# A change to a kernel

A Trainium2 kernel in raw Bass. Each change is traced through the code before it is run; then its result is given, and at the end why.

## The inputs

From the reference program:

~~~python
D_MODEL = 1024
BATCH = 1
SEQ = 128
DEPTH = 2
DEC_BATCH = 1
DEC_SEQ = 128
PAST_LEN = 128
GRID_W = 64
EPS = 1e-6
MIN_GATE = 1e-30
ROPE_BASE = 10000.0
Q_BLOCK = 128
H_DA = 8
DA_QK = 32
DA_V = 64
H_RET = 4
RET_DK = 64
RET_DV = 64
RET_CHUNK = 64
H_HG = 4
HG_DK = 64
HG_DV = 64
HG_CHUNK = 16
D_DA_QK = H_DA * 2 * DA_QK
D_DA_V = H_DA * DA_V
D_RET_QK = H_RET * RET_DK
D_RET_V = H_RET * RET_DV
D_HG_K = H_HG * HG_DK
D_HG_V = H_HG * HG_DV
IN_SPLITS = (D_DA_QK, D_DA_QK, D_DA_V,
             D_RET_QK, D_RET_QK, D_RET_V, D_RET_V,
             D_HG_K, D_HG_K, D_HG_K, D_HG_V, D_HG_V)
D_IN = 2 * D_DA_QK + D_DA_V + 2 * D_RET_QK + 2 * D_RET_V + 3 * D_HG_K + 2 * D_HG_V
D_MIX = D_DA_V + D_RET_V + D_HG_V
N_EXPERTS = 16
N_GROUPS = 4
EXPERTS_PER_GROUP = 4
TOP_K = 2
D_EXPERT = 512
MASKED_SCORE = -2.0
kernel_name = "hybrid_diffusion_prefix_step"
~~~

The reference program's inputs, by name, type and shape:

~~~text
x_prompt: float32 [1, 128, 1024]
x_sample: float32 [1, 128, 1024]
cache_k: float32 [1, 2, 128, 8, 2, 32]
cache_v: float32 [1, 2, 128, 8, 64]
state_ret: float32 [1, 2, 2, 4, 64, 64]
state_hgrn: float32 [1, 2, 2, 4, 64, 64]
c: float32 [1, 1024]
c_ctx: float32 [1024]
w_in: float32 [2, 1024, 3840]
w_out: float32 [2, 1024, 1024]
w_ada: float32 [2, 1024, 6144]
b_ada: float32 [2, 6144]
norm_mix: float32 [2, 1024]
norm_ffn: float32 [2, 1024]
da_qnorm: float32 [2, 32]
da_knorm: float32 [2, 32]
da_lambda: float32 [2, 4, 32]
da_subln: float32 [2, 64]
ret_decay: float32 [2, 2, 4]
ret_norm: float32 [2, 64]
hg_lb: float32 [2, 256]
hg_norm: float32 [2, 64]
w_router: float32 [1024, 16]
router_bias: float32 [16]
w_gate: float32 [2, 16, 1024, 512]
w_up: float32 [2, 16, 1024, 512]
w_down: float32 [2, 16, 512, 1024]
~~~

## The kernel

This version passes the check below. Parts that the changes do not touch are left out, as marked.

~~~python
import itertools
import math
from contextlib import ExitStack
import numpy as np
import concourse.bass as bass
from concourse import mybir
from concourse.alu_op_type import AluOpType as ALU
P = 128
D = 1024
KC = D // P
L = 2
NG = 2
D_IN = 3840
NH, DQ, DV = 8, 32, 64
HR, DR = 4, 64
NE, DE = 16, 512
KE = DE // P
# ... lines 18 to 23 stand in the diff
FAR = 1024.0
IN_BLOCKS = (("f", 2816, 512), ("q", 2560, 256), ("a", 0, 512), ("b", 512, 512),
             ("i", 3328, 512), ("v", 1024, 512), ("s", 2048, 512), ("r", 1536, 512))
ADA_BEHIND = ((2, 3, 3, 3, 3, 2, 3, 2), (1, 2, 2, 3, 2, 2, 2, 1))
T_Q, T_K, T_V, T_RV, T_RG, T_GI, T_GG = 0, 512, 1024, 1536, 1792, 2048, 2304
T_OF = {"a": T_Q, "b": T_K, "v": T_V, "s": T_RV, "i": T_GI}
N_TOK = 2560
LN_LOW = 2.0 ** -60
GRID_W = 64
def host_constants():
    t = np.arange(P)
    c = {}
    c["ident"] = np.eye(P)
# ... lines 37 to 43 left out
    c["masks"] = np.concatenate(masks, 1)
    u, i = t[:, None], t[None, :]
    c["tri"] = np.concatenate([u <= i, u >= i, u > i, u < i], 1)
    c["dist"] = np.stack([np.maximum(i - u, 0), np.maximum(u - i, 0)], 1).reshape(P, -1)
    c["inpos"] = np.concatenate([i + 1, P - i], 1) * np.ones((P, 1))
    c["endpos"] = np.stack([P - 1 - t, t], 1)
    at = [(32 * (2 * a + h), g) for h in range(2) for a in range(2) for g in range(NG)]
    c["pickm"] = np.stack([t == row + g for row, g in at], 1)
    at = [(32 * j, g) for j in range(4) for g in range(NG)]
    c["pickg"] = np.stack([(t == row + g) | (t == row + NG) for row, g in at], 1)
    rows = P // GRID_W
    inv = 10000.0 ** (-np.arange(DQ // 4) / (DQ // 4))
    ang = np.concatenate([np.repeat(np.arange(rows), GRID_W)[:, None] * inv, np.tile(np.arange(GRID_W), rows)[:, None] * inv], -1)
    c["cos"] = np.repeat(np.cos(ang), 2, axis=1)
    sn = np.sin(ang)
    c["sin"] = np.stack([-sn, sn], -1).reshape(P, DQ)
    c["slot"] = np.tile(np.arange(SLOTS)[None], (P, 1))
    c["rank4"] = np.tile(np.arange(4, 0, -1)[None], (P, 1))
    c["rank16"] = np.tile(np.arange(NE, 0, -1)[None], (P, 1))
    li = [0.8 - 0.6 * math.exp(-0.3 * l) for l in range(L)]
    c["lami"] = np.tile(np.array([[a, 1.0 - a] for a in li]).reshape(1, -1), (P, 1))
    return {k: np.ascontiguousarray(v, dtype=np.float32) for k, v in c.items()}
class Ledger:
# ... lines 67 to 78 left out
    def value(self, sem, where, n, cum, turn):
# ... lines 80 to 82 left out
        l = L if where == "end" else int(where[1])
        v = n + t("start") + sum(t(f"L{i}") for i in range(l)) + sum(t(f"A{i}") for i in range(l))
        if where[0] in "TA":
            v += t(f"L{l}")
# ... lines 87 to 90 left out
TURNS = NE // 2
SECTIONS = [f"{w}{l}" for l in range(L) for w in "LTA"] + ["end"]
class Counts:
# ... lines 94 to 99 left out
    def find(self, label, l=None):
        l = self.l if l is None else l
        for w in ((f"T{l}", self.led.turn), f"L{l}", f"A{l}", "start", "end"):
# ... lines 103 to 106 left out
    def before(self, sem, l=None):
        return self.value(sem, f"L{self.l if l is None else l}", 0)
# ... lines 109 to 135 left out
    def loads(self, s):
# ... lines 137 to 141 left out
def build(nc, io, known, final=False):
    f32 = mybir.dt.float32
# ... lines 144 to 147 left out
    ap = io["ap"]
    v = nc.vector
    with ExitStack() as ctx:
        sems = {}
        def S(name):
            if name not in sems:
                sems[name] = ctx.enter_context(nc.semaphore(name))
            return sems[name]
        def sb(name, *shape):
            return ctx.enter_context(nc.sbuf_tensor(name, [P, *shape], f32))
        ps = ctx.enter_context(nc.psum_tensor("ps", [P, 8, BLK], f32))
        ring = sb("ring", RING, KH, BLK)
        x = sb("x", NG, D)
        proj = sb("proj", NG, N_TOK)
        xs = sb("xs", NG, D)
# ... lines 163 to 179 stand in the diff
        sq, t1, nsq = sb("sq", D), sb("t1", D), sb("nsq", BLK)
        xy = sb("xy", 2, HR, NG * P)
        X, Y = xy[:, 0], xy[:, 1]
        F = sb("F", HR, NG * P)
        A = sb("A", NG, HR, P)
        e2 = sb("e2", 2, BLK)
        tots = e2[:].rearrange("p a n -> p (a n)")
        kd = sb("kd", 2, HR, 2 * DR)
        qT, kTs, cT = sb("qT", NG, 4, P), sb("kT", 4, P), sb("cT", 4, 2, P)
        eP = sb("eP", 2, 4 * BLK)
        wT = sb("wT", 2, 2 * BLK)
        rqT, rkT = sb("rqT", 2, NG * P), sb("rkT", 2, NG * P)
        rqi = sb("rqi", 2, HR // 2, P)
        rA = sb("rA", NG, HR, P)
        stout = sb("stout", 2, HR, DR)
        gt, seatno = sb("gt", NG, NE), sb("seatno", NG, NE)
        need = sb("need", 8)
        roundsf = sb("roundsf", L + 1)
        roundsi = ctx.enter_context(nc.sbuf_tensor("roundsi", [P, L + 1], mybir.dt.int32))
        rt = sb("rt", 14, NG, NE)
        pf = proj[:].rearrange("p g n -> p (g n)")
        ge, gs, act = (pf[:, i * BLK:(i + 1) * BLK] for i in range(3))
        actT = pf[:, 3 * BLK:4 * BLK].rearrange("p (k s) -> p k s", k=KE)
        xT = pf[:, 4 * BLK:6 * BLK].rearrange("p (k s) -> p k s", k=KC)
        ys = pf[:, 6 * BLK:8 * BLK].rearrange("p (h n) -> p h n", h=2)
        seat, seatG, seatT = (pf[:, 4 * D + i * NG * P:4 * D + (i + 1) * NG * P].rearrange("p (g s) -> p g s", g=NG) for i in range(3))
        rows = xs[:].rearrange("p g (k q) -> p g k q", k=KC)
        gbuf1 = xy[:].rearrange("p a h t -> p a (h t)")
        gbuf2 = eP[:].rearrange("p a n -> p (a n)")[:, 0:NG * D].rearrange("p (g n) -> p g n", g=NG)
        swish_of = {"gg": sq[:, 0:BLK].rearrange("p (g n) -> p g n", g=NG), "rg": sq[:, BLK:D].rearrange("p (g n) -> p g n", g=NG)}
        zero = e2[:, 0, 0:BLK // 2]
        zeros = zero.bitcast(mybir.dt.bfloat16)
# ... lines 212 to 226 left out
        w_in = ap["w_in"].rearrange("l (p k) n -> p l k n", k=KC)
        w_ada = ap["w_ada"].rearrange("l (p k) (v n) -> p l k v n", k=KC, n=D)
        w_out = ap["w_out"].rearrange("l (p k) n -> p l k n", k=KC)
# ... lines 230 to 233 left out
        w_gate = ap["w_gate"].rearrange("l e (p k) f -> p (l e) k f", k=KC)
        w_up = ap["w_up"].rearrange("l e (p k) f -> p (l e) k f", k=KC)
        w_down = ap["w_down"].rearrange("l e (p k) d -> p (l e) k d", k=KE)
        block = ctx.enter_context(nc.Block())
        def one(i):
            return slice(i, i + 1)
        def count_of_rounds(e, i):
            e.sem_inc(S("rounds_seen"), 1)
            return e.value_load(roundsi[0:1, one(i)], min_val=0, max_val=4 * L)
        @block.sync
        def _(sp):
# ... lines 245 to 258 left out
            def load_ada(l, what, k):
                wide = lambda s: ring[:, s:s + 1].rearrange("p o k n -> p o (k n)").rearrange("p o (v n) -> p o v n", v=2)
                a, b = ADA[what]
                load(wide, w_ada[:, one(l), k, a:b + 1:b - a])
            for l in range(L):
                c.l = l
                led.where = f"L{l}"
# ... lines 266 to 269 left out
                for (name, col, n), behind in zip(IN_BLOCKS, ADA_BEHIND[l]):
                    for r in range(2):
                        load(lambda s: ring[:, s:s + 1, :, 0:n], w_in[:, one(l), KH * r:KH * (r + 1), col:col + n])
# ... lines 273 to 276 left out
                for i in range(4):
                    for r in range(2):
                        load(lambda s: ring[:, s:s + 1, :, 0:256], w_out[:, one(l), KH * r:KH * (r + 1), i * 256:(i + 1) * 256])
                until = sp.alloc_register(f"rounds_until{l}")
                with sp.Fori(c.cum[l], until) as r:
                    c.t = r
                    led.where = f"T{l}"
                    for t in range(TURNS):
                        led.turn = t
                        for w in (w_gate, w_up):
                            for half in range(2):
                                for e in range(2):
                                    load(lambda s: ring[:, s:s + 1], w[:, one(l * NE + t * 2 + e), KH * half:KH * (half + 1)])
                        for half in range(2):
                            for e in range(2):
                                load(lambda s: ring[:, s:s + 1].rearrange("p o k n -> p o (k n)").rearrange("p o (k n) -> p o k n", k=KE // 2),
                                     w_down[:, one(l * NE + t * 2 + e), KE // 2 * half:KE // 2 * (half + 1), :])
                    led.where = "rounds"
                    sp.wait_ge(S("rounds"), l + 2)
                    sp.reg_load(until, roundsi[0:1, one(l + 1)])
# ... lines 297 to 299 left out
        def _(pe):
# ... lines 301 to 310 left out
            def slot():
                s = n_slots[0] % RING
                n_slots[0] += 1
                pe.wait_ge(S(f"slot{s}_loaded"), c.loads(s))
# ... lines 315 to 329 left out
                    last = nc.tensor.transpose(ps[:, b, i * P:(i + 1) * P], src, C["ident"][:])
# ... lines 331 to 336 left out
            def transposed(stage, rows):
                for g in range(NG):
                    pe.wait_ge(c.of(rows, g), c.at(rows, g))
# ... lines 340 to 368 left out
            for l in range(L):
# ... lines 370 to 381 left out
                if l == 0:
                    for step in EARLY[0:5]:
                        ada_step(*step)
                    pe.wait_ge(c.of("begin_dma"), c.at("begin_dma"))
# ... lines 386 to 520 left out
                def ret_scores(g):
                    for hl in range(2):
                        pe.wait_ge(S(f"bank{4 + 2 * g + hl}_free"), c.claim(4 + 2 * g + hl))
                    pe.wait_ge(c.of("projS", "r", 0), c.at("projS", "r", 0))
                    pe.wait_ge(c.of("projS", "r", 1), c.at("projS", "r", 1))
                    for hp in range(2):
                        for hl in range(2):
                            q = slice(64 * hl, 64 * hl + 64)
                            last = mm(ps[:, 4 + 2 * g + hl, hp * P:(hp + 1) * P], rkT[q, hp, tok(g)], rqT[q, hp, tok(g)], start=True, stop=True)
                            if hp:
                                last.then_inc(c.fills(4 + 2 * g + hl, "rS", g, hl), 1)
# ... lines 532 to 588 left out
                pe.wait_ge(c.of("later_dma"), c.at("later_dma"))
# ... lines 590 to 666 left out
                with pe.Fori(c.cum[l], c.cum[l + 1]) as r:
                    c.t = r
                    led.where = f"T{l}"
                    for t in range(TURNS):
                        led.turn = t
                        pe.wait_ge(c.of("seat", 0), c.at("seat", 0))
                        for half in range(2):
                            pe.wait_ge(S(f"bank{half}_free"), c.claim(half))
                            for k in range(KH):
                                for g in range(NG):
                                    last = mm(ps[:, half, k * P:(k + 1) * P], rows[:, g, KH * half + k, :], seat[:, g, :], start=(g == 0), stop=(g == 1))
                            last.then_inc(c.fills(half, "xT", half), 1)
                        for i in range(2):
                            pe.wait_ge(S(f"bank{2 + i}_free"), c.claim(2 + i))
                            for half in range(2):
                                pair = [slot(), slot()]
                                pe.wait_ge(c.of("xTs", half), c.at("xTs", half))
                                for k in range(KH):
                                    for e, s in enumerate(pair):
# ... lines 686 to 699 left out
                        for half in range(2):
                            pair = [slot(), slot()]
                            rows_of = [ring[:, s].rearrange("p k n -> p (k n)").rearrange("p (k n) -> p k n", k=KE // 2) for s in pair]
                            for h in range(2):
                                for k in range(KE // 2):
                                    for e, s in enumerate(pair):
                                        kk = KE // 2 * half + k
                                        last = mm(ps[64 * e:64 * e + 64, 2 + h, :], actT[:, kk, 64 * e:64 * e + 64], rows_of[e][:, k, h * BLK:(h + 1) * BLK], start=(kk == 0), stop=(kk == KE - 1), skip_group_check=True)
# ... lines 708 to 721 left out
                for b in range(4, 8):
                    last = mm(ps[:, b, :], zeros[:, 0:P], zeros[:, 0:BLK], start=False, stop=True, skip_group_check=True)
# ... lines 724 to 726 left out
        def _(dve):
            c = Counts(led, S)
            led.where = "start"
            tt, ts, stt = v.tensor_tensor, v.tensor_scalar, v.scalar_tensor_tensor
            step = ["dve_step"]
            def st(ins, *label):
                ins.then_inc(c.makes(*(label or (step[0],))), 1)
                dve.wait_ge(S(c.last[0]), c.last_value())
# ... lines 735 to 742 left out
            st(v.memset(s0r[:].rearrange("p r h e -> p (r h e)"), 0.0), "s0r_zero")
            led.found[("start", "eps",)] = ("dve_step", "start", 1)
            dve.wait_ge(c.of("cond_dma"), c.at("cond_dma"))
            dve.wait_ge(c.of("sile"), c.at("sile"))
            st(ts(t1[:, 0:16], sile[:].rearrange("p g k -> p (g k)"), 1.0, None, ALU.add))
            st(v.reciprocal(t1[:, 16:32], t1[:, 0:16]))
            st(tt(silT[:, :, 0:NG].rearrange("p k g -> p g k"), condT[:], t1[:, 16:32].rearrange("p (g k) -> p g k", k=KC), ALU.mult), "silT", 0)
            led.found[(led.where, "silT")] = led.found[(led.where, "silT", 0)]
            for l in range(L):
                c.l = l
                led.where = f"L{l}"
                modT = modTs[:, l]
                def normed(stage):
                    for g in range(NG):
                        dve.wait_ge(c.of(stage + "r", g), c.at(stage + "r", g))
                        st(ts(xs[:, g], x[:, g], stat[:, g, 2:3], None, ALU.mult), stage, g)
                def modulation_by_feature(l, norm):
# ... lines 760 to 762 left out
                    tt(both.rearrange("p a k g -> p k a g"), ps[:, b, 0:2 * KC * NG].rearrange("p (k a g) -> p k a g", a=2, g=NG),
                       badaTs[:, l, 2 * norm:2 * norm + 2].rearrange("p a (k o) -> p k a o", o=1).broadcast_to([P, KC, 2, NG]), ALU.add).then_inc(c.freed(("modT", l, norm)), 1)
                    dve.wait_ge(S(c.last[0]), c.last_value())
                    st(stt(out=modTs[:, l, 2 * norm + 1], in0=modTs[:, l, 2 * norm + 1], scalar=1.0, in1=nrmTs[:, l, norm].rearrange("p (k o) -> p k o", o=1).broadcast_to([P, KC, NG]), op0=ALU.add, op1=ALU.mult), "modS", l, norm)
                normed("xn1")
                def shifted(stage, a):
                    if c.l or a:
                        dve.wait_ge(c.of("modS", l, a, l=l - (a == 0)), c.at("modS", l, a, l=l - (a == 0)))
                    for h in range(2):
                        dve.wait_ge(c.of(stage + "T", 0, h), c.at(stage + "T", 0, h))
                        b = c.bank(stage + "T", 0, h)
                        for k in range(4):
                            kc = 4 * h + k
                            ins = ts(hnT[:, kc, 0:P], ps[:, b, k * P:(k + 1) * P], modT[:, 2 * a + 1, kc, 0:1], modT[:, 2 * a, kc, 0:1], ALU.mult, ALU.add)
                        ins.then_inc(c.freed((stage + "T", 0, h), stage + "S", 0, h), 1)
                        dve.wait_ge(S(c.last[0]), c.last_value())
                if l == 0:
# ... lines 780 to 784 left out
                    dve.wait_ge(c.of("mod_dma"), c.at("mod_dma"))
                    bound = t1[:, 0:HR]
                    st(tt(bound, lbin[:, 0], lbin[:, 1], ALU.max))
                    for l_ in range(L):
                        st(tt(lbt[:, l_], lbin[:, l_], bound, ALU.subtract), "lbd", l_)
                    modulation_by_feature(0, 0)
                    for k in range(KC):
                        ins = ts(hnT[:, k, 0:P], hnT[:, k, 0:P], modT[:, 1, k, 0:1], modT[:, 0, k, 0:1], ALU.mult, ALU.add)
# ... lines 793 to 795 left out
                    st(tt(bound, lbin[:, 0], lbin[:, 1], ALU.add))
                    st(v.reciprocal(t1[:, HR:2 * HR], bound))
                    for l_ in range(L):
                        st(tt(lbin[:, l_], lbin[:, l_], t1[:, HR:2 * HR], ALU.mult))
                    st(tt(bound, lbin[:, 0], lbin[:, 1], ALU.add))
                    st(tt(lbt[:, 0], lbin[:, 0], lbin[:, 0], ALU.subtract))
                    st(tt(lbt[:, 1], bound, lbin[:, 0], ALU.subtract))
                    st(ts(oml[:].rearrange("p l h -> p (l h)"), lbt[:].rearrange("p l h -> p (l h)"), -1.0, 1.0, ALU.mult, ALU.add))
                else:
                    shifted("hn1", 0)
                def layer_constants():
                    dve.wait_ge(c.of("params"), c.at("params"))
                    dve.wait_ge(c.of("later_dma"), c.at("later_dma"))
                    st(v.tensor_copy(lams[:], C["lami"][:, l * 2:l * 2 + 2]))
                    st(tt(t1[:, 0:32], lamp[:, 0], lamp[:, 1], ALU.mult))
                    st(tt(t1[:, 32:64], lamp[:, 2], lamp[:, 3], ALU.mult))
                    st(red(lam[:, 0:2], t1[:, 0:64].rearrange("p (a b) -> p a b", a=2)), "lamsum", 0)
                    dve.wait_ge(c.of("lamexp"), c.at("lamexp"))
# ... lines 814 to 820 stand in the diff
                        q = slice(64 * hl, 64 * hl + 64)
                        st(v.tensor_copy(rdecH[q], rdec[q].rearrange("p (r hp hl) -> p hl r hp", r=2, hl=2)[:, hl]), "rdecn", hl)
                    led.found[(led.where, "rdecn", 0)] = led.found[(led.where, "rdecn", 1)]
                def retention_decays():
                    dve.wait_ge(c.of("decT"), c.at("decT"))
                    tb = t1[:, 0:BLK].rearrange("p (h t) -> p h t", h=HR)
                    for d, half in enumerate((decT[:], tb)):
                        st(tt(half, half, C["tri"][:, d * P:(d + 1) * P].rearrange("p (o t) -> p o t", o=1).broadcast_to([P, HR, P]), ALU.mult))
                    st(tt(decT[:], decT[:], tb, ALU.add), "decS", 0)
                dhd = lambda a: a.rearrange("p (h t) -> p h t", h=2)
                lb, one_less = lbt[:, l], oml[:, l]
                def gates(p):
# ... lines 833 to 835 left out
                    ts(E, ps[:, b], -80.0, None, ALU.max).then_inc(c.freed(("projP", "f", p), "zc", p), 1)
                    dve.wait_ge(S(c.last[0]), c.last_value())
                    dve.wait_ge(c.of("ze", p), c.at("ze", p))
                    st(ts(R, E, 1.0, None, ALU.add))
                    st(v.reciprocal(R, R))
                    for hl in range(2):
                        h = 2 * p + hl
                        for d, to in enumerate((X, Y)):
                            q = slice(64 * d, 64 * d + 64)
                            lab = ("hk", p) if (hl and d) else ()
                            st(stt(out=to[q, h, :], in0=E[q, 256 * hl:256 * (hl + 1)], scalar=one_less[q, h:h + 1], in1=F[q, h, :], op0=ALU.mult, op1=ALU.mult), *lab)
                    for h in (2 * p, 2 * p + 1):
                        st(ts(F[:, h, :], F[:, h, :], one_less[:, h:h + 1], lb[:, h:h + 1], ALU.mult, ALU.add))
                    st(ts(R, R, 1e-30, None, ALU.max), "hf", p)
                def queries(p):
# ... lines 851 to 853 left out
                    st(ts(E, E, 1.0, None, ALU.add))
# ... lines 855 to 858 left out
                def swish(name, col):
                    for g in range(NG):
                        e = swish_of[name][:, g]
                        dve.wait_ge(c.of(name, g), c.at(name, g))
                        st(ts(e, e, 1.0, None, ALU.add))
# ... lines 864 to 866 left out
                def evac_block(name):
                    dve.wait_ge(c.of("projP", name, 0), c.at("projP", name, 0))
                    b = c.bank("projP", name, 0)
                    v.tensor_copy(proj[:, 0, T_OF[name]:T_OF[name] + BLK], ps[:, b]).then_inc(c.freed(("projP", name, 0), "projS", name, 0), 1)
                    dve.wait_ge(S(c.last[0]), c.last_value())
                def diagonal(g):
# ... lines 873 to 875 left out
                    tt(A[:, g], ps[:, b].rearrange("p (h t) -> p h t", h=HR), C["ident"][:].rearrange("p (o t) -> p o t", o=1).broadcast_to([P, HR, P]), ALU.mult).then_inc(c.freed(("hD", g)), 1)
                    dve.wait_ge(S(c.last[0]), c.last_value())
                def level(g, lv):
# ... lines 879 to 884 left out
                    st(tt(keep, keep, other.broadcast_to([P, HR, P // (2 * b), b]), ALU.mult), "hX", g, lv + 1)
                    for r in range(2):
                        bank = 4 + 2 * g + r
                        at = (2 * lv + r) * 64
                        mask = C["masks"][:, at:at + 64].bitcast(mybir.dt.int32).rearrange("p (o n b) -> p o n b", o=1, b=b).broadcast_to([P, HR, 64 // b, b])
# ... lines 890 to 892 left out
                def merged(g):
                    dve.wait_ge(c.of("hY", g, NLV), c.at("hY", g, NLV))
                    first, second = (Y, X) if g else (X, Y)
                    st(v.tensor_copy(F[0:64, :, tok(g)], first[0:64, :, tok(g)]))
                    st(v.tensor_copy(F[64:128, :, tok(g)], second[64:128, :, tok(g)]), "hM", g)
                def both_of(g):
                    return proj[:, g, 0:D].rearrange("p (a d) -> p a d", d=DQ)
                def squares_of_maps(g):
                    dve.wait_ge(c.of("projS", "a", g), c.at("projS", "a", g))
                    dve.wait_ge(c.of("projS", "b", g), c.at("projS", "b", g))
                    st(tt(t1[:], proj[:, g, 0:D], proj[:, g, 0:D], ALU.mult))
                    st(red(stat[:, g, 32:64], t1[:].rearrange("p (a d) -> p a d", d=DQ)), "qkm", g)
                def normed_maps(g):
                    both = both_of(g)
                    dve.wait_ge(c.of("qkr", g), c.at("qkr", g))
                    st(tt(both, both, stat[:, g, 32:64].rearrange("p (a o) -> p a o", o=1).broadcast_to([P, 32, DQ]), ALU.mult))
                    for r in range(2):
                        lab = ("qkn", g) if (not g and r) else ()
                        st(tt(both[:, 2 * NH * r:2 * NH * (r + 1)], both[:, 2 * NH * r:2 * NH * (r + 1)], wqk[:, r].rearrange("p (o d) -> p o d", o=1).broadcast_to([P, 2 * NH, DQ]), ALU.mult), *lab)
                def rotated_maps(g):
                    both = both_of(g)
                    if g:
                        pairs = both.rearrange("p a (i z) -> p a i z", z=2)
                        cs = C["cos"][:].rearrange("p (o d) -> p o d", o=1).broadcast_to([P, 32, DQ])
                        sn = C["sin"][:].rearrange("p (o i z) -> p o i z", o=1, z=2).broadcast_to([P, 32, DQ // 2, 2])
                        rot = t1[:].rearrange("p (a i z) -> p a i z", i=DQ // 2, z=2)
# ... lines 919 to 921 left out
                        st(tt(both, both, t1[:].rearrange("p (a d) -> p a d", d=DQ), ALU.add), "qkn", g)
                def group_norm(read, n, w, g, at, base):
# ... lines 924 to 930 left out
                    tt(out, ps[:, b, 0:m].rearrange("p (h d) -> p h d", h=n), sums.rearrange("p (h o) -> p h o", o=1).broadcast_to([P, n, 64]), ALU.mult).then_inc(c.freed(read), 1)
                    dve.wait_ge(S(c.last[0]), c.last_value())
                    ins = tt(out, out, w[:].rearrange("p (o d) -> p o d", o=1).broadcast_to([P, n, 64]), ALU.mult)
                    return ins, out
                def da_norm(g, p, *label):
                    n = 8 // (1 + g)
                    ins, _ = group_norm(("dao", g, p), n, subln, g, 16 + 4 * p, 256 * p)
# ... lines 938 to 946 left out
                def maxima(g, p):
# ... lines 948 to 954 left out
                    st(ts(neg, mx, -DQ ** -0.5, None, ALU.mult), "nmax", g, p)
                def differences(g, p):
# ... lines 957 to 963 left out
                    for hd in range(n // 2):
                        i0 = 2 * hd
                        first, second = (eP[:, s, i * nk * P:(i + 1) * nk * P] for i in (i0, i0 + 1))
# ... lines 967 to 969 left out
                def ret_decayed(g):
                    for hl in range(2):
                        dve.wait_ge(c.of("rS", g, hl), c.at("rS", g, hl))
                        pick = lambda a: a.rearrange("p (hp hl) t -> p hl hp t", hl=2)[:, hl]
                        lab = ("rA", g) if hl else ()
                        tt(pick(rA[:, g]), ps[:, 4 + 2 * g + hl, 0:256].rearrange("p (h t) -> p h t", h=2), pick(decT[:]), ALU.mult).then_inc(c.freed(("rS", g, hl), *lab), 1)
# ... lines 976 to 1025 left out
                tt(kd[:, 0].rearrange("p h (r d) -> p h r d", r=2), ps[:, c.bank("rkd"), 0:256].rearrange("p (h o d) -> p h o d", h=HR, o=1).broadcast_to([P, HR, 2, DR]), decend[:].rearrange("p h (r o) -> p h r o", o=1).broadcast_to([P, HR, 2, DR]), ALU.mult).then_inc(c.freed(("rkd",), "rkdS"), 1)
# ... lines 1027 to 1069 left out
                def first_best(vals, rank, n, pick, tmp):
                    m = stat[:, 0, 0:NG]
                    bc = lambda a: a.rearrange("p (g o) -> p g o", o=1).broadcast_to([P, NG, n])
# ... lines 1073 to 1090 left out
                for g in range(NG):
                    for h in range(2):
                        if (2 * g + h) % 2:
                            dve.wait_ge(c.of("rows", g, h), c.at("rows", g, h))
                            b = c.bank("rows", g, h)
                            v.tensor_copy(xs[:, g, h * BLK:(h + 1) * BLK], ps[:, b]).then_inc(c.freed(("rows", g, h), "rowsS", g, h), 1)
# ... lines 1097 to 1101 left out
                v.tensor_copy(total, ps[:, 2, NG * NE:2 * NG * NE].rearrange("p (g e) -> p g e", g=NG)).then_inc(c.freed(("ahead",)), 1)
# ... lines 1103 to 1112 left out
                with dve.Fori(c.cum[l], c.cum[l + 1]) as r:
# ... lines 1114 to 1139 left out
                    ts(seatno[:], seatno[:], -float(SLOTS), None, ALU.add).then_inc(S("later_seats"), 1)
# ... lines 1141 to 1143 left out
                for g in range(NG):
                    for h in range(2):
# ... lines 1146 to 1148 left out
                        tt(t1[:, 0:BLK], ps[:, 4 + 2 * g + h], gbuf2[:, g, sl], ALU.mult).then_inc(c.freed(("y", 2 * g + h)), 1)
# ... lines 1150 to 1153 left out
        def _(acte):
            c = Counts(led, S)
            led.where = "start"
            def st(ins, *label):
                ins.then_inc(c.makes(*(label or (step[0],))), 1)
                acte.wait_ge(S(c.last[0]), c.last_value())
# ... lines 1160 to 1176 left out
            acte.wait_ge(c.of("cond_dma"), c.at("cond_dma"))
# ... lines 1178 to 1180 left out
            acte.wait_ge(c.of("begin_dma"), c.at("begin_dma"))
            for l in range(L):
# ... lines 1183 to 1212 left out
                if l == 0:
# ... lines 1214 to 1221 left out
                    acte.wait_ge(c.of("lbd", L - 1), c.at("lbd", L - 1))
# ... lines 1223 to 1230 left out
                def layer_constants():
                    acte.wait_ge(c.of("params"), c.at("params"))
                    acte.wait_ge(c.of("later_dma"), c.at("later_dma"))
# ... lines 1234 to 1236 left out
                    st(ex_(rdec[:], rdec[:]), "rdec", 0)
                    led.found[(led.where, "rdec")] = led.found[(led.where, "rdec", 0)]
                    acte.wait_ge(c.of("rdecn", 0), c.at("rdecn", 0))
                    acte.wait_ge(S("x2"), c.before("x2"))
                    for d in range(2):
                        for h in range(HR):
                            lab = ("decT", 0) if (d and h == HR - 1) else ()
                            st(ex_(t1[:, h * P:(h + 1) * P] if d else decT[:, h], C["dist"][:, d * P:(d + 1) * P], rdec[:, d * HR + h:d * HR + h + 1]), *lab)
                    led.found[(led.where, "decT")] = led.found[(led.where, "decT", 0)]
                    for d in range(2):
                        for hp in range(2):
                            st(ex_(decin[:, d, hp], C["inpos"][:, d * P:(d + 1) * P], rdecH[:, d, hp:hp + 1]), "decin", 2 * d + hp)
                    led.found[(led.where, "decin")] = led.found[(led.where, "decin", 3)]
                    for d in range(2):
                        st(ex_(decend[:, :, d], rdec[:, d * HR:(d + 1) * HR], C["endpos"][:, d:d + 1]), "decend", d)
                    led.found[(led.where, "decend")] = led.found[(led.where, "decend", 1)]
                def evac_block(name):
                    evac(("projP", name, 1), proj[:, 1, T_OF[name]:T_OF[name] + BLK], "projS", name, 1)
# ... lines 1255 to 1265 left out
                def exponentials(g, p):
# ... lines 1267 to 1269 left out
                    for j in range(4):
                        for mi in range(nm):
                            i = mi * 4 + j
                            ins = ex_(eP[:, s, i * nk * P:(i + 1) * nk * P], ps[:, 4 + j, mi * nk * P:(mi + 1) * nk * P], DQ ** -0.5, bias=neg[:, i:i + 1], accum_out=sums[:, i:i + 1])
# ... lines 1274 to 1276 left out
                def weights(g, p):
                    s = eslot(g, p)
                    for i in range(2):
                        evac(("wPT", g, p, i), wT[:, s, i * BLK:(i + 1) * BLK], "wT", g, p, i)
                def end_state(i, name, out):
                    evac((name + "state",), None, name + "stateS", fn=lambda src: nc.scalar.copy(stout[:, i].rearrange("p h e -> p (h e)"), src[:, 0:256]))
                    for d in range(2):
                        store(ap[out][0].rearrange("l r h d e -> r d l h e")[d, :, one(l)].rearrange("d l h e -> d (l h) e"), stout[64 * d:64 * d + 64, i])
# ... lines 1285 to 1300 left out
                for g in range(NG):
                    acte.wait_ge(c.of("qkm", g), c.at("qkm", g))
                    rstd(g, slice(32, 64), DQ, ("qkr", g))
# ... lines 1304 to 1324 left out
                ret_columns(1, rkT, DR ** -0.5)
# ... lines 1326 to 1328 left out
                store(ap["o_k"][0].rearrange("l t h r d -> t l (h r d)")[:, one(l)].rearrange("t l n -> t (l n)"), proj[:, 0, T_K:T_K + BLK])
                store(ap["o_v"][0].rearrange("l t h d -> t l (h d)")[:, one(l)].rearrange("t l n -> t (l n)"), proj[:, 0, T_V:T_V + BLK])
# ... lines 1331 to 1343 left out
                evac(("router",), None, "rexp", fn=lambda src: ex_(rt[:, 0].rearrange("p g e -> p (g e)"), src[:, 0:NG * NE], -1.0))
                acte.wait_ge(c.of("stored"), c.at("stored"))
                for g in range(NG):
                    evac(("rows", g, 0), xs[:, g, 0:BLK], "rowsS", g, 0)
# ... lines 1348 to 1359 left out
                        evac(("actT",), None, "actTs", fn=lambda src: nc.scalar.copy(actT, src.rearrange("p (k s) -> p k s", k=KE)))
                        evac(("yP", 0), ys[:, 0], "ys", 0)
                step[0] = "act_step"
                led.where = f"A{l}"
            led.where = "end"
            acte.wait_ge(S("x2"), 1 + NG * L)
            acte.dma_start(ap["o_yp"][0], x[:, 0]).then_inc(S("stored"), 16)
            acte.dma_start(ap["o_ys"][0], x[:, 1]).then_inc(S("stored"), 16)
            acte.wait_ge(S("stored"), c.value("stored", "end", 0) + 32)
        @block.gpsimd
        def _(pool):
# ... lines 1371 to 1388 stand in the diff
            for l in range(L):
                c.l = l
                led.where = f"L{l}"
# ... lines 1392 to 1409 stand in the diff
                    pool.dma_start(dst, src).then_inc(S("params"), 16)
                led.made("params", ("params",), 16 * len(loads))
                if l:
                    pool.wait_ge(S("rounds"), l + 1)
                    c.cum[l] = count_of_rounds(pool, l)
                def put(ins, *label):
                    ins.then_inc(c.makes(*label), 1)
                    pool.wait_ge(S(c.last[0]), c.last_value())
                for p in range(2):
                    pool.wait_ge(c.of("hq", p), c.at("hq", p))
                    pool.wait_ge(c.of("hf", p), c.at("hf", p))
# ... lines 1421 to 1427 left out
                for lv in range(NLV):
                    b = 1 << lv
                    for g in range(NG):
# ... lines 1431 to 1434 left out
                        put(g_.tensor_tensor(keep, keep, other.broadcast_to([P, HR, P // (2 * b), b]), ALU.mult), "hY", g, lv + 1)
                pool.wait_ge(c.of("gate_rows"), c.at("gate_rows"))
                for a in range(2):
                    for h in range(2):
                        row = 32 * (2 * a + h)
                        pool.dma_start(modG[row:row + NG, l], ap["b_ada"][one(l), (2 + 3 * a) * D + h * BLK:(2 + 3 * a) * D + (h + 1) * BLK].broadcast_to([NG, BLK]), accum_op=ALU.add).then_inc(S("bias"), 16)
                led.made("bias", ("bias",), 64)
                pool.wait_ge(c.of("bias"), c.at("bias"))
                for a in range(2):
                    for h in range(2):
                        row = 32 * (2 * a + h)
                        pool.dma_start(gates_out[l, a, :, h * BLK:(h + 1) * BLK], modG[row:row + NG, l]).then_inc(S("gates_out"), 16)
                led.made("gates_out", ("gates_out",), 64)
                pool.wait_ge(c.of("gates_out"), c.at("gates_out"))
                for a, (buf, name) in enumerate(((gbuf1, "gate1"), (gbuf2, "gate2"))):
                    if a == 0:
                        for g in range(NG):
                            pool.wait_ge(c.of("hM", g), c.at("hM", g))
                    else:
                        for g in range(NG):
                            pool.wait_ge(c.of("mixed", g), c.at("mixed", g))
                    for g in range(NG):
# ... lines 1457 to 1483 stand in the diff
~~~

## The check

Each version is built for the chip and then run in the instruction-level simulator with its race detector on. The run must end, and the outputs must be finite and agree with the reference within bounds. A version can fail by a data race, a semaphore race, a deadlock, NaN or inf, wrong values, a read of memory that it has not written, or a refusal by the build. The simulator fills memory that was never written with NaN and refuses most reads of bytes that still belong to an earlier tile.

## Change 1, to the kernel above

~~~diff
--- before.py
+++ after.py
@@ -18,6 +18,7 @@
 SLOTS = 64
 EPS = 1e-6
 NLV = 7
+N_ROW = 408
 RING = 8
 KH = KC // 2
 BLK = 512
@@ -163,17 +164,31 @@
         hnT = sb("hnT", KC, NG * P)
         modX, modG = sb("modX", BLK), sb("modG", L, BLK)
         modTs = sb("modT", L, 4, KC, NG)
-        C = {n: sb("c_" + n, a.shape[1]) for n, a in io["consts"].items()}
+        C = {}
+        for pack in ("begin", "later"):
+            tile, at = sb("c_" + pack, io["widths"][pack]), 0
+            for n in io["packs"][pack]:
+                C[n] = tile[:, at:at + io["consts"][n].shape[1]]
+                at += io["consts"][n].shape[1]
+            C[pack] = tile
         condT, silT, sile = sb("condT", NG, KC), sb("silT", KC, 32), sb("sile", NG, KC)
-        lbin, lbt, oml = sb("lbin", L, HR), sb("lbt", L, HR), sb("oml", L, HR)
+        mods = sb("mods", L * 7 * KC)
+        part = lambda t, at, n: t[:, at:at + n]
+        lbin = part(mods, L * 6 * KC, L * HR).rearrange("p (l h) -> p l h", l=L)
+        lbt, oml = sb("lbt", L, HR), sb("oml", L, HR)
         epsc = sb("epsc", 1)
-        nrmTs, badaTs = sb("nrmT", L, 2, KC), sb("badaT", L, 4, KC)
-        wqk, lamp = sb("wqk", 2, DQ), sb("lamp", 4, DQ)
-        subln, rnorm, hnorm = sb("subln", DV), sb("rnorm", DR), sb("hnorm", DR)
-        rdec, rdecH = sb("rdec", 2 * HR), sb("rdecH", 2, HR // 2)
-        ctxk, ctxv = sb("ctxk", BLK), sb("ctxv", BLK)
+        nrmTs = part(mods, 0, L * 2 * KC).rearrange("p (l a k) -> p l a k", l=L, a=2)
+        badaTs = part(mods, L * 2 * KC, L * 4 * KC).rearrange("p (l a k) -> p l a k", l=L, a=4)
+        rowp = sb("rowp", N_ROW)
+        wqk = part(rowp, 0, 2 * DQ).rearrange("p (a d) -> p a d", a=2)
+        lamp = part(rowp, 64, 4 * DQ).rearrange("p (a d) -> p a d", a=4)
+        subln, rnorm, hnorm = (part(rowp, 192 + 64 * i, 64) for i in range(3))
+        rdec, rbias = part(rowp, 384, 2 * HR), part(rowp, 392, NE)
+        rdecH = sb("rdecH", 2, HR // 2)
+        ctx_ = sb("ctx", 2, BLK)
+        ctxk, ctxv = ctx_[:, 0], ctx_[:, 1]
         s0r, s0h = sb("s0r", 2, HR, DR), sb("s0h", HR, DR)
-        wrt, rbias = sb("wrt", KC, NE), sb("rbias", NE)
+        wrt = C["wrt"].rearrange("p (k e) -> p k e", k=KC)
         lam, lams = sb("lam", 8), sb("lams", 2)
         decT, decin, decend = sb("decT", HR, P), sb("decin", 2, HR // 2, P), sb("decend", HR, 2)
         stat = sb("stat", NG, 64)
@@ -814,7 +829,7 @@
                     st(tt(lam[:, 4:5], lam[:, 2:3], lam[:, 3:4], ALU.subtract))
                     st(tt(lam[:, 5:6], lam[:, 4:5], lams[:, 0:1], ALU.add))
                     st(ts(lam[:, 6:7], lam[:, 5:6], -1.0, None, ALU.mult))
-                    st(ts(subln[:], subln[:], lams[:, 1:2], None, ALU.mult))
+                    st(ts(subln, subln, lams[:, 1:2], None, ALU.mult))
                     dve.wait_ge(c.of("rdec"), c.at("rdec"))
                     st(ts(rdec[:], rdec[:], -1.0, None, ALU.mult))
                     for hl in range(2):
@@ -1371,18 +1386,10 @@
             c = Counts(led, S)
             led.where = "start"
             g_ = nc.gpsimd
-            bc = lambda a: a.rearrange("(o n) -> o n", o=1).broadcast_to([P, a.shape[0]])
-            first = [(condT[:, 0], ap["c_ctx"].rearrange("(p k) -> p k", k=KC)),
-                     (condT[:, 1], ap["c"][0].rearrange("(p k) -> p k", k=KC))]
-            begin = [(x[:, 0], ap["x_prompt"][0]), (x[:, 1], ap["x_sample"][0])]
-            begin += [(C[n][:], io["cap"][n]) for n in ("ident", "pickm")]
-            later = [(C[n][:], io["cap"][n]) for n in io["consts"] if n not in ("ident", "pickm")]
-            later += [(wrt[:], ap["w_router"].rearrange("(p k) e -> p k e", k=KC)), (rbias[:], bc(ap["router_bias"]))]
-            bT = lambda r: r.rearrange("l (p k) -> p (l k)", k=KC)
-            mods = [(nrmTs[:, l_, a], bT(ap[n][one(l_)])) for l_ in range(L) for a, n in enumerate(("norm_mix", "norm_ffn"))]
-            mods += [(badaTs[:, l_, a], bT(ap["b_ada"][one(l_), vec * D:(vec + 1) * D])) for l_ in range(L) for a, vec in enumerate((0, 1, 3, 4))]
-            mods += [(lbin[64 * d:64 * d + 64, l_], ap["hg_lb"][l_]) for l_ in range(L) for d in range(2)]
-            for name, lot in (("cond_dma", first), ("begin_dma", begin), ("mod_dma", mods), ("later_dma", later)):
+            for name, lot in (("cond_dma", [(condT[:], ap["cond"])]),
+                              ("begin_dma", [(x[:, 0], ap["x_prompt"][0]), (x[:, 1], ap["x_sample"][0]), (C["begin"][:], ap["begin"])]),
+                              ("mod_dma", [(mods[:], ap["mods"])]),
+                              ("later_dma", [(C["later"][:], ap["later"])])):
                 for dst, src in lot:
                     pool.dma_start(dst, src).then_inc(S(name), 16)
                 led.made(name, (name,), 16 * len(lot))
@@ -1392,18 +1399,10 @@
                 if l:
                     for g in range(NG):
                         pool.wait_ge(c.of("mixed", g, l=l - 1), c.at("mixed", g, l=l - 1))
-                rb = lambda name, a, n: ap[name][one(l), a:a + n].broadcast_to([P, n])
-                loads = [(wqk[:, 0], rb("da_qnorm", 0, DQ)), (wqk[:, 1], rb("da_knorm", 0, DQ)),
-                         (lamp[:].rearrange("p a d -> p (a d)"), ap["da_lambda"].rearrange("l a d -> l (a d)")[one(l)].broadcast_to([P, 4 * DQ])),
-                         (subln[:], rb("da_subln", 0, DV)), (rnorm[:], rb("ret_norm", 0, DR)), (hnorm[:], rb("hg_norm", 0, DR)),
-                         (ctxk[:], ap["cache_k"][0].rearrange("l t h r d -> t l (h r d)")[:, one(l)].rearrange("t l n -> t (l n)")),
-                         (ctxv[:], ap["cache_v"][0].rearrange("l t h d -> t l (h d)")[:, one(l)].rearrange("t l n -> t (l n)"))]
-                loads += [(rdec[:], ap["ret_decay"].rearrange("l r h -> l (r h)")[one(l)].broadcast_to([P, 2 * HR]))]
-                states = ap["state_ret"][0].rearrange("l r (hp hl) d e -> hl r d l hp e", hl=2)
+                loads = [(rowp[:], ap["rows"][one(l)].broadcast_to([P, N_ROW])), (ctx_[:], ap["ctx"][l]), (s0h[:], ap["s0h"][l])]
                 for i in range(2):
                     q = slice(64 * i, 64 * i + 64)
-                    loads += [(s0h[q], ap["state_hgrn"][0].rearrange("l r h d e -> r d l h e")[i, :, one(l)].rearrange("d l h e -> d (l h) e"))]
-                    loads += [(s0r[q, d].rearrange("p (hp hl) e -> p hl hp e", hl=2)[:, i], states[i, d, :, one(l)].rearrange("d l h e -> d (l h) e")) for d in range(2)]
+                    loads += [(s0r[q, d].rearrange("p (hp hl) e -> p hl hp e", hl=2)[:, i], ap["s0r"][l, q, d]) for d in range(2)]
                 if not l:
                     pool.wait_ge(c.of("s0r_zero"), c.at("s0r_zero"))
                 for dst, src in loads:
@@ -1457,27 +1456,48 @@
                         pool.dma_start(buf[:, g, :], gates_out[l, a, g:g + 1].broadcast_to([P, D])).then_inc(S(name), 16)
                     led.made(name, (name,), 16 * NG)
     return dict(led.count), dict(led.found)
-_INS = ["x_prompt", "x_sample", "cache_k", "cache_v", "state_ret", "state_hgrn", "c", "c_ctx", "w_in", "w_out", "w_ada", "b_ada",
-        "norm_mix", "norm_ffn", "da_qnorm", "da_knorm", "da_lambda", "da_subln", "ret_decay", "ret_norm", "hg_lb", "hg_norm",
-        "w_router", "router_bias", "w_gate", "w_up", "w_down"]
+_INS = ["x_prompt", "x_sample", "w_in", "w_out", "w_ada", "b_ada", "w_gate", "w_up", "w_down"]
+def packed(inputs, consts):
+    by_part = lambda a: np.asarray(a).reshape(P, -1)
+    feature = lambda a: np.asarray(a).reshape(L, P, KC).transpose(1, 0, 2)
+    bada = np.asarray(inputs["b_ada"]).reshape(L, 6, P, KC)
+    lb = np.asarray(inputs["hg_lb"]).reshape(L, HR, DR).transpose(2, 0, 1)
+    packs = {"begin": ("ident", "pickm")}
+    packs["later"] = tuple(n for n in consts if n not in packs["begin"])
+    out = {"cond": np.concatenate([by_part(inputs["c_ctx"]), by_part(inputs["c"])], 1)}
+    out["mods"] = np.concatenate([np.stack([feature(inputs["norm_mix"]), feature(inputs["norm_ffn"])], 2).reshape(P, -1),
+                                  bada[:, (0, 1, 3, 4)].transpose(2, 0, 1, 3).reshape(P, -1),
+                                  np.concatenate([lb, lb], 0).reshape(P, -1), np.zeros((P, L * (KC - HR)), np.float32)], 1)
+    for n, names in packs.items():
+        out[n] = np.concatenate([consts[i] for i in names], 1)
+    flat = lambda n: np.asarray(inputs[n]).reshape(L, -1)
+    out["rows"] = np.concatenate([flat(n) for n in ("da_qnorm", "da_knorm", "da_lambda", "da_subln", "ret_norm", "hg_norm", "ret_decay")]
+                                 + [np.tile(np.asarray(inputs["router_bias"]).reshape(1, -1), (L, 1))], 1)
+    out["ctx"] = np.stack([np.asarray(inputs[n])[0].reshape(L, P, BLK) for n in ("cache_k", "cache_v")], 2)
+    out["s0h"] = np.asarray(inputs["state_hgrn"])[0].transpose(0, 1, 3, 2, 4).reshape(L, P, HR, DR)
+    ret = np.asarray(inputs["state_ret"])[0].reshape(L, 2, HR // 2, 2, DR, DR)
+    out["s0r"] = ret.transpose(0, 3, 4, 1, 2, 5).reshape(L, P, 2, HR // 2, DR)
+    return {n: np.ascontiguousarray(a, dtype=np.float32) for n, a in out.items()}, packs
 _OUTS = [("o_yp", (1, P, D)), ("o_ys", (1, P, D)), ("o_k", (1, L, P, NH, 2, DQ)), ("o_v", (1, L, P, NH, DV)),
          ("o_ret", (1, L, 2, HR, DR, DR)), ("o_hg", (1, L, 2, HR, DR, DR))]
 def kernel(**inputs):
     import concourse.bacc as bacc
     from concourse.bass_utils import run_bass_kernel_spmd
     arrays = {"in_" + n: np.ascontiguousarray(inputs[n]) for n in _INS}
-    arrays["in_hg_lb"] = np.ascontiguousarray(inputs["hg_lb"].reshape(L, HR, DR).transpose(0, 2, 1))
     consts = host_constants()
-    arrays.update({"const_" + n: a for n, a in consts.items()})
+    consts["wrt"] = np.ascontiguousarray(np.asarray(inputs["w_router"]).reshape(P, KC * NE))
+    small, packs = packed(inputs, consts)
+    arrays.update({"in_" + n: a for n, a in small.items()})
+    names = list(_INS) + list(small)
     known = None
     for nth in range(3):
         nc = bacc.Bacc("TRN2", target_bir_lowering=False, num_devices=1, dynamic_dma_scratch_size=2048)
         dram = {n: nc.dram_tensor(n, a.shape, mybir.dt.from_np(a.dtype), kind="ExternalInput").ap() for n, a in arrays.items()}
         outs = {n: nc.dram_tensor("out_" + n, shape, mybir.dt.float32, kind="ExternalOutput").ap() for n, shape in _OUTS}
-        aps = {n: dram["in_" + n] for n in _INS}
+        aps = {n: dram["in_" + n] for n in names}
         aps.update(outs)
         aps["gates"] = nc.dram_tensor("gates", (L, 2, NG, D), mybir.dt.float32, kind="Internal").ap()
-        io = {"ap": aps, "consts": consts, "cap": {n: dram["const_" + n] for n in consts}}
+        io = {"ap": aps, "consts": consts, "packs": packs, "widths": {n: small[n].shape[1] for n in packs}}
         known = build(nc, io, known, nth == 2)
     r = run_bass_kernel_spmd(nc, [arrays], core_ids=[0])
     return tuple(r.results[0]["out_" + n] for n, _ in _OUTS)
~~~

### Trace

1. The diff, in its order.
 - Constant `N_ROW = 408`.
 - Tiles: `C` becomes slices of two packs, `c_begin` and `c_later`. `mods` holds `nrmTs`, `badaTs` and `lbin`. `rowp` holds `wqk`, `lamp`, the three norms, `rdec` and `rbias`. `ctx_` holds `ctxk` and `ctxv`. `wrt` becomes a slice of the later pack.
 - DVE: `subln[:]` becomes `subln`.
 - Pool start: four lots of fewer DMAs, semaphores `cond_dma`, `begin_dma`, `mod_dma`, `later_dma`.
 - Pool layer: `loads` becomes `rowp`, `ctx_`, `s0h` and four `s0r` pieces, on `params`.
 - Host: `packed`, the new input list, `io["packs"]` and `io["widths"]`.

2. `mods` widths. The tile is `L * 7 * KC` = 112 floats. `nrmTs` is 0..32, `badaTs` starts at 32 with 64 floats and ends at 96, and `lbin` starts at 96 with 8. The host joins 32 + 64 + 8 + `L * (KC - HR)` = 8 zeros, which is 112.
 Orders: stacking two (P, L, KC) arrays on axis 2 gives (P, L, 2, KC), matching `(l a k)`. `bada[:, (0, 1, 3, 4)]` is (L, 4, P, KC), and transpose (2,0,1,3) gives (P, L, 4, KC). `lb` is (64, L, HR) doubled to 128 partitions, which is what the two removed `lbin` loads wrote. Values agree.

3. `rowp` widths. 32 + 32 + 128 + 3·64 + 8 + 16 = 408. Offsets: `lamp` 64, norms 192, 256 and 320, `rdec` 384, `rbias` 392 to 408. The host concatenates in the same order, with `router_bias` last, tiled to both layers. It fits if the norms are 64 wide, as the removed `rb(..., 0, DV)` reads suggest.

4. States and caches. `s0h`: (L, r, h, d, e) with transpose (0,1,3,2,4) gives (L, r, d, h, e), so partitions 64r + d, then h, e. The removed per-r load did the same.
 `s0r`: reshape (L, r, hp, hl, d, e), transpose (0,3,4,1,2,5) gives (L, hl, d, r, hp, e). For i = 1, `ap["s0r"][l, q, d]` is partitions 64..127, direction d, [64, 2, 64]. The destination `[:, i]` of `p hl hp e` is also [64, 2, 64], with hl = 1. It agrees.
 `ctx`: (L, P, 2, 512), keys at 0 and values at 1. The zeroing of `s0r` is still awaited through `s0r_zero`.

5. Constant packs. `consts["wrt"]` is added before `packed`, so `later` includes it, and each slice start is the running sum in the same order as `np.concatenate`. `widths` comes from the packed arrays. Element (p, k·16 + e) of the reshaped router weight is row 8p + k, the old layout. PE waits with `pe.wait_ge(c.of("later_dma"), c.at("later_dma"))` inside the layer before its later work. `ident` and `pickm` still come under `begin_dma`. Slices of an access pattern take `[:]`, rearrange and bitcast like tensors, for instance `C["masks"][:, at:at + 64].bitcast(...)`.

6. Shapes of the new DMAs. `x`, `begin`, `mods`, `later`, `rows`, `ctx` and `s0h` match exactly. One does not match in rank: `(condT[:], ap["cond"])` is [128, 2, 8] against [128, 16]. Both hold 16 contiguous floats per partition, with c_ctx first and c second. Does the builder insist on equal shapes? No printed line decides it; this stays a possible refusal, since the bytes themselves agree.

7. Counts. Each start lot records `16 * len(lot)`: 16, 48, 16, 16. Per layer there are 3 + 4 = 7 loads, and `led.made("params", ("params",), 16 * len(loads))` records 112. Waits take the recorded totals, so no wait is stranded or met early.

8. First reads of what moved. `rbias` was written by `later_dma`, once. Now it is written under `params`. DVE's `layer_constants` waits both `c.of("params")` and `c.of("later_dma")`, so DVE reads of `rbias` after it are ordered behind the first write. That side closes.

9. Last reads of what moved. Does any `rowp` member live longer than its reload permits? In layer 1, Pool executes
 `pool.wait_ge(c.of("mixed", g, l=l - 1), c.at("mixed", g, l=l - 1))` for both g, then starts the 7 loads, and only afterwards `pool.wait_ge(S("rounds"), l + 1)`.
 The reload is therefore held by layer 0's `mixed` alone. `wqk`, `lamp`, `subln`, `rnorm`, `hnorm` and `rdec` are used in the maps, decays and group norms that form the mixer output, and were reloaded under that same wait before.
 `rbias` is different: a router bias is used after the router logits. Those reach `rt` by `evac(("router",), None, "rexp", ...)`, and DVE's `first_best` selection follows. The router input depends on the residual after the mixer, so on `mixed`. The exact `rbias` read is among omitted DVE lines before `first_best`.

10. Could another wait order it? Pool's last work in layer 0 is the `gate2` load, whose wait is again `mixed`; nothing printed after it waits on a DVE router label. The `rounds` wait, which would follow the routing, comes after the `params` loads. DVE does not wait on layer 1's `params` until its own layer 1. So the order is: `mixed` (layer 0) releases Pool's DMA into `rowp[:, 392:408]`, while DVE, after the same `mixed`, still has layer 0's router to run. The DMA writes and the DVE reads of those 64 bytes per partition have no edge in either direction. The Trainium skill's architecture page states that engines run in parallel and synchronise only through semaphores, so unsynchronised access to the same memory is a hazard.

11. Does equal data excuse it? Both rows of `rows` hold the same `router_bias`, so values would stay right. The check runs a race detector on accesses, and a write overlapping an unordered read is a race whatever the bytes. In the version before, `rbias` was written once and had no such overlap.

12. Remaining places. `ctx_` is read in attention, before `mixed`; `s0h` and `s0r` keep their earlier guard. `mods` and both packs are written once, so they have no reload hazard. `b_ada` stays an input for the gate bias DMA. Space barely moves, since the tiles are mainly regrouped.

13. Weighing. The layout and counts hold. The rank mismatch on `condT` is an open possibility of an earlier refusal. The stronger finding is the layer 1 reload of `rowp`, which now covers `rbias` under a wait that precedes layer 0's router read. The forecast is a data race on `rowp`, between Pool's `params` DMA for layer 1 and DVE's routing in layer 0.

Verdict before the run: it fails with a data race (chance of passing: 12 in 100).

### Result

The version failed with a data race.

~~~text
RaceCondition: Single-core race (core 0)
READ(rowp) without proper synchronization with prior op WRITE(rowp) that updates params to 128, but this READ only waited on params >= 112. The prior op is SDMA packets on SWDGE queue 0 (qPoolDynamic) engines 0,1,2,3,4,5,6,7,8,9,10,11,12,13,14,15 (#25 on engine 0).
Prior Instruction I-8432 :  PL DMACopy wait:S[mixed]>=3 out=[dt.float32@rowp_set:[[408, 128], [1, 408]]] in=[dt.float32@in_rows_set+408:[[0, 128], [1, 408]]] queue=qPoolDynamic mode=Copy oob_is_err=True cce_op=AluOpType.bypass single_packet=False ant_dge_precooked=False  update:S[params]+=16
Current Instruction I-5562 : DVE TensorTensor wait:S[dve_step]>=119 out=[dt.float32@rt_set+64:[[448, 128], [1, 32]]] in=[dt.float32@rt_set+32:[[448, 128], [1, 32]], dt.float32@rowp_set+392:[[408, 128], [0, 2], [1, 16]]] op=AluOpType.add  update:S[dve_step]++1
~~~

## Trying a fix

Step 10 found it: DVE's I-5562 reads `rbias` at `rowp_set+392` knowing only `params` 112. Pool's I-8432, behind `mixed`, writes all 408 columns for layer 1 and raises it to 128. The bias needs storage written once, so it joins the `later` pack.

~~~diff
--- before.py
+++ after.py
@@ -19,5 +19,5 @@
 EPS = 1e-6
 NLV = 7
-N_ROW = 408
+N_ROW = 392
 RING = 8
 KH = KC // 2
@@ -184,5 +184,5 @@
         lamp = part(rowp, 64, 4 * DQ).rearrange("p (a d) -> p a d", a=4)
         subln, rnorm, hnorm = (part(rowp, 192 + 64 * i, 64) for i in range(3))
-        rdec, rbias = part(rowp, 384, 2 * HR), part(rowp, 392, NE)
+        rdec, rbias = part(rowp, 384, 2 * HR), C["rbias"]
         rdecH = sb("rdecH", 2, HR // 2)
         ctx_ = sb("ctx", 2, BLK)
@@ -1472,6 +1472,5 @@
         out[n] = np.concatenate([consts[i] for i in names], 1)
     flat = lambda n: np.asarray(inputs[n]).reshape(L, -1)
-    out["rows"] = np.concatenate([flat(n) for n in ("da_qnorm", "da_knorm", "da_lambda", "da_subln", "ret_norm", "hg_norm", "ret_decay")]
-                                 + [np.tile(np.asarray(inputs["router_bias"]).reshape(1, -1), (L, 1))], 1)
+    out["rows"] = np.concatenate([flat(n) for n in ("da_qnorm", "da_knorm", "da_lambda", "da_subln", "ret_norm", "hg_norm", "ret_decay")], 1)
     out["ctx"] = np.stack([np.asarray(inputs[n])[0].reshape(L, P, BLK) for n in ("cache_k", "cache_v")], 2)
     out["s0h"] = np.asarray(inputs["state_hgrn"])[0].transpose(0, 1, 3, 2, 4).reshape(L, P, HR, DR)
@@ -1487,4 +1486,5 @@
     consts = host_constants()
     consts["wrt"] = np.ascontiguousarray(np.asarray(inputs["w_router"]).reshape(P, KC * NE))
+    consts["rbias"] = np.tile(np.asarray(inputs["router_bias"]).reshape(1, -1), (P, 1))
     small, packs = packed(inputs, consts)
     arrays.update({"in_" + n: a for n, a in small.items()})
~~~

`rbias` is then written only by `later_dma`, which DVE awaits in `layer_constants`, and the reload of 392 columns covers only members reloaded under `mixed` before. The 16 columns move between tiles, so the space total holds, and no DMA count changes. The slice keeps its shape [P, NE]. What remains is a second race or a layout slip that the first race hid; neither shows in the printed lines. Chance of passing: 90 in 100.

The patched version passed the check.

The run confirms that `rbias` as a once-loaded slice of the `later` pack passes the race detector. The patch cures the fault: the reload no longer touches the bias, no wait was added, and no DMA came back. It gives up only the bias's place in `rowp`; the host now repeats it over 128 partitions. The patched version was not run on a chip.

## Why change 1 failed

The rule is that a read must be ordered with every overlapping write; it comes from the message. Before change 1, `rbias` had its own tile, loaded once among the `later` DMAs, so no later write existed for the routing reads to be ordered against.

On a chip the unordered access is real, but both rows of `rows` carry the same bias, so the reload rewrites equal bytes. The Trainium skill's architecture page calls unsynchronised access a hazard; whether an equal rewrite can disturb a read is unclear here and was not run.

The trace in hindsight. The trace's forecast was right, and for the real cause. Steps 9 and 10 decided it: the reload held only by `mixed`, with the `rounds` wait later. The exact `rbias` read was on left-out lines, so step 9 inferred it; the message confirms it. Step 7's total of 112 holds too.

Step 12 is false in "`mods` and both packs are written once": DVE rewrites `lbin`, now inside `mods`, in place. The single load is right, and DVE's wait on `mod_dma` precedes those writes. Step 2 miscounts "the two removed `lbin` loads": the removed line issued four, two per layer; the layout it compares is right.

Step 6's doubt over `condT` [128, 2, 8] against [128, 16] is settled: the program was built and simulated, and the patched version passed with that line unchanged. Step 12's claim on `ctx_` rested on left-out reads; the patched version's pass bears it out.

To carry over. When a change packs separately loaded small operands into one tile that is reloaded per layer, check each member's last reader against the wait that releases the reload, above all a member formerly loaded once.
